# A change to a kernel

A Trainium2 kernel in raw Bass. Each change is traced through the code before it is run; then its result is given, and at the end why.

## The inputs

From the reference program:

~~~python
D_MODEL = 1024
BATCH = 1
SEQ = 1024
DEPTH = 1
HEAD_DIM = 64
SB_HEADS = 8
SB_WIDTH = SB_HEADS * HEAD_DIM
CONV_GROUPS = 4
CONV_WIDTH_CH = CONV_GROUPS * HEAD_DIM
MEM_HEADS = 4
MEM_WIDTH = MEM_HEADS * HEAD_DIM
MIX_WIDTH = SB_WIDTH + CONV_WIDTH_CH + MEM_WIDTH
N_MEM = 256
CONV_K = 3
SB_BLOCK = 128
EPS = 1e-6
SPLIT_POINTS = [
    SB_WIDTH,
    2 * SB_WIDTH,
    3 * SB_WIDTH,
    3 * SB_WIDTH + CONV_WIDTH_CH,
    3 * SB_WIDTH + 2 * CONV_WIDTH_CH,
    3 * SB_WIDTH + 3 * CONV_WIDTH_CH,
    3 * SB_WIDTH + 3 * CONV_WIDTH_CH + MEM_WIDTH,
]
PROJ_WIDTH = 3 * SB_WIDTH + 3 * CONV_WIDTH_CH + MEM_WIDTH + MIX_WIDTH
_first_inputs = first_inputs
_narrow_inputs = first_inputs
GRID_W = 64
CTX_LEN = 256
N_Q_HEADS = 8
N_KV_HEADS = 2
Q_GROUP = N_Q_HEADS // N_KV_HEADS
ATT_Q_W = N_Q_HEADS * HEAD_DIM
ATT_KV_W = N_KV_HEADS * HEAD_DIM
Q_BLOCK = 128
ROPE_THETA = 10000.0
ROPE_AXIS_DIM = HEAD_DIM // 2
HY_W = D_MODEL // 4
HY_ORDER = 2
HY_SHORT = 3
def setup_inputs(seed=0):
    out = dict(first_inputs(seed))
    for name, value in second_inputs(seed + 1).items():
        if name != "x":
            out[name + "_2"] = value
    for name, value in third_inputs(seed + 2).items():
        if name != "x":
            out[name + "_3"] = value
    return out
def setup_inputs(seed=0):
    import zlib
    import numpy as np
    out = dict(_drawn_inputs(seed))
    spreads = {}
    factors = {'ctx_2': 8.0,
     'c_ctx_2': 4.371,
     'norm1_g_2': 7.047,
     'norm2_g_2': 7.163,
     'q_gain_2': 8.0,
     'k_gain_2': 8.0,
     'hy_short_b_2': 8.0,
     'hy_f_b1_2': 7.163,
     'hy_f_b2_2': 6.294,
     'hy_f_freq_2': 8.0}
    for name, (base, spread) in spreads.items():
        noise = np.random.default_rng([zlib.crc32(name.encode()), seed]).standard_normal(out[name].shape)
        drawn = base * np.exp(spread * noise) if base else spread * noise
        out[name] = jnp.asarray(drawn.astype(out[name].dtype))
    for name, factor in factors.items():
        out[name] = (out[name] * factor).astype(out[name].dtype)
    return out
~~~

## The kernel

This version passes the check below. Parts that the changes do not touch are left out, as marked.

~~~python
from contextlib import ExitStack
import numpy as np
import concourse.bass as bass
from concourse import mybir
from concourse.bass import ds
F32 = mybir.dt.float32
I32 = mybir.dt.int32
U32 = mybir.dt.uint32
ALU = mybir.AluOpType
ACT = mybir.ActivationFunctionType
AX = mybir.AxisListType
P = 128
T = 1024
HALF = 512
D = 1024
KD = D // P
# ... lines 17 to 32 left out
    def sb(self, name, shape, dt=F32):
        return self.ctx.enter_context(self.nc.sbuf_tensor(f"{self.name}_{name}", shape, dt))
    def ps(self, name, shape):
        return self.ctx.enter_context(self.nc.psum_tensor(f"{self.name}_{name}", shape, F32))
    def sem(self, name):
        self.sems.append(self.nc.alloc_semaphore(f"{self.name}_{name}"))
        return self.sems[-1]
    def block(self):
        return self.ctx.enter_context(self.nc.Block())
# ... lines 42 to 56 left out
    rest = [(n // 2, n % 2, min(P, n_cols - n * P)) for n in range(2 * full_pairs, n_tiles)]
# ... lines 58 to 77 left out
        block = ph.block()
# ... lines 79 to 193 left out
def stream_gemm_phase(nc, name, w_dram, act_dram, out_dram):
    KC, N = act_dram.shape[0] // P, w_dram.shape[1]
    NT = N // P
# ... lines 197 to 204 left out
        loaded = [ph.sem(f"loaded{r}") for r in range(RING)]
        hi_ready, w_lo_ready = ph.sem("hi_ready"), ph.sem("w_lo_ready")
        x_lo_ready = [ph.sem(f"x_lo_ready{h}") for h in range(2)]
        summed, copied, stored = ph.sem("summed"), ph.sem("copied"), ph.sem("stored")
        block = ph.block()
# ... lines 210 to 238 left out
        def _(pool):
            for c in range(KC):
                r, s = c % RING, c % 2
                pool.wait_ge(hi_ready, 2 * c + 2)
                nc.gpsimd.tensor_tensor(x_part[s][1][:, HALF:T], x_sb[r][:, HALF:T], x_part[s][0][:, HALF:T].bitcast(F32),
                                        ALU.subtract).then_inc(x_lo_ready[1], 1)
# ... lines 245 to 258 left out
        def _(act):
            act.wait_ge(summed, KC)
            for n in range(NT):
                for h in range(2):
                    nc.scalar.activation(out_sb[n][:, h * HALF:(h + 1) * HALF], acc[n][h][:, :], ACT.Copy).then_inc(copied, 1)
def transpose_phase(nc, name, ident, src_dram, dst, tokens):
    KC = src_dram.shape[1] // P
# ... lines 266 to 268 left out
        rows = [ph.sb(f"rows{s}", [P, KC * P]) for s in range(2)]
# ... lines 270 to 273 left out
        block = ph.block()
        @block.sync
        def _(sp):
            def load(i, s):
                sp.dma_start(rows[s][:, :], src_dram[ds((i * 2 + s) * P, P), :]).then_inc(rows_loaded[s], 16)
            for s in range(2):
                load(0, s)
            if pairs > 1:
                with sp.Fori(1, pairs) as i:
                    for s in range(2):
                        sp.wait_ge(turned_ready[s], i * NB)
                        load(i, s)
# ... lines 286 to 297 left out
        def _(dve):
            for s in range(2):
                dve.sem_inc(copied[s], NB)
            with dve.Fori(0, pairs) as i:
                for s in range(2):
                    for b in range(NB):
                        dve.wait_ge(turned_ready[s], i * NB + (b + 1))
                        nc.vector.tensor_copy(dst[:, 4 * b:4 * b + 4, ds((i * 2 + s) * P, P)],
                                              turned[s][b][:, :, :]).then_inc(copied[s], 1)
def norm_phase(nc, name, sum_matrix, src, dst, groups, g_vecs, tokens=T, scale_cols=None, shift_cols=None, src_dram=None,
               store_dram=None, eps=EPS, bound=ALU.add):
    chunks = [c for g, _ in groups for c in g]
    KC = len(chunks)
    SQUARES = 4
    halves = [(h, min(HALF, tokens - h)) for h in range(0, tokens, HALF)]
    with Phase(nc, name) as ph:
# ... lines 314 to 321 left out
        ln_ready, inv_ready, scaled, shifted = ph.sem("ln_ready"), ph.sem("inv_ready"), ph.sem("scaled"), ph.sem("shifted")
        stored = ph.sem("stored")
        block = ph.block()
# ... lines 325 to 397 left out
        def _(dve):
# ... lines 399 to 407 left out
            def finish(k):
# ... lines 409 to 412 left out
                for c in groups[g][0]:
                    if g_vecs:
                        nc.vector.scalar_tensor_tensor(out=dst[:, c, t0:t0 + tn], in0=src[:, c, t0:t0 + tn], scalar=gain[:, c:c + 1],
                                                       in1=inv[k % 2][:, 0:tn], op0=ALU.mult, op1=ALU.mult).then_inc(scaled, 1)
                    else:
                        nc.vector.tensor_tensor(dst[:, c, t0:t0 + tn], src[:, c, t0:t0 + tn], inv[k % 2][:, 0:tn],
                                                ALU.mult).then_inc(scaled, 1)
# ... lines 420 to 430 left out
def load_columns(eng, dst, vec, sem):
    eng.dma_start(dst, vec.rearrange("(c p) -> p c", p=P), allow_slow_non_contiguous=True).then_inc(sem, 16)
def attend_phase(nc, name, ident, n_heads, parts, v_src, out_dram, out_row0, dv, nk, scale, causal_mask=None):
    NQ, NB = T // P, nk // P
    TILES = 2 * NQ
# ... lines 436 to 438 left out
    def blocks(i):
        return i + 1 if causal_mask is not None else NB
    with Phase(nc, name) as ph:
# ... lines 442 to 449 left out
            vT_sb, v_sb = vT_sb * 2, v_sb * 2
        probs = [ph.sb(f"probs{b}", [P, nk]) for b in range(2)]
        probsT = [ph.sb(f"probsT{b}", [P, NB, P]) for b in range(2)]
        out_sb = [ph.sb(f"out{s}", [P, T]) for s in range(2)]
# ... lines 454 to 460 stand in the diff
        v_turned, v_ready = ph.sem("v_turned"), ph.sem("v_ready")
        scores_ready, top_ready, neg_ready = ph.sem("scores_ready"), ph.sem("top_ready"), ph.sem("neg_ready")
        probs_ready, inv_ready, divided = ph.sem("probs_ready"), ph.sem("inv_ready"), ph.sem("divided")
        turned_ready, turned_copied, o_ready = ph.sem("turned_ready"), ph.sem("turned_copied"), ph.sem("o_ready")
        o_copied, stored = ph.sem("o_copied"), [ph.sem(f"stored{s}") for s in range(2)]
        zeroed = ph.sem("zeroed")
        v_turns = [0] if v_one else [0, NQ - 1]
        block = ph.block()
# ... lines 469 to 471 left out
        def _(sp):
# ... lines 473 to 481 left out
            if pairs > 1:
                with sp.Fori(1, pairs) as pair:
                    sp.wait_ge(scores_ready, pair * TILES)
# ... lines 485 to 487 left out
        def _(pe):
            if any(narrow):
                pe.wait_ge(zeroed, 2 * sum(narrow))
            with pe.Fori(0, pairs) as pair:
                def score(j):
# ... lines 493 to 495 left out
                            pe.wait_ge(loaded[x], pair * (16 * NL) + 16 * NL)
                    if i == 0 and (s == 0 or not v_one):
                        if s == 1:
                            pe.wait_ge(turned_copied, pair * TILES + (j - 1))
# ... lines 500 to 518 stand in the diff
                    s, i = tiles[j]
                    pe.wait_ge(divided, pair * TILES + (j + 1))
                    if j >= 1:
                        pe.wait_ge(turned_copied, pair * TILES + j)
                    if j in v_turns:
                        pe.wait_ge(v_ready, pair * len(v_turns) + (v_turns.index(j) + 1))
                    for b in range(blocks(i)):
                        tr = nc.tensor.transpose(turned[:, b, :], probs[j % 2][:, b * P:(b + 1) * P], ident[:, :])
                    tr.then_inc(turned_ready, 1)
                def product(j):
                    s, i = tiles[j]
                    pe.wait_ge(turned_copied, pair * TILES + (j + 1))
                    if i % 4 == 0 and j >= 8:
                        pe.wait_ge(o_copied, pair * 4 + (j // 4 - 1))
                    for b in range(blocks(i)):
                        mm = nc.tensor.matmul(o_ps[i // 4][0:dv, (i % 4) * P:(i % 4 + 1) * P], v_sb[s][:, b, v0(s):v0(s) + dv],
                                              probsT[j % 2][:, b, :], start=(b == 0), stop=(b == blocks(i) - 1))
                    mm.then_inc(o_ready, 1)
                for j in range(TILES + 2):
                    if j < TILES:
                        score(j)
                    if 1 <= j <= TILES:
# ... lines 541 to 545 left out
        def _(dve):
            with dve.Fori(0, pairs) as pair:
                def inverse(j):
                    dve.wait_ge(probs_ready, pair * TILES + (j + 1))
                    nc.vector.reciprocal(inv[j % 2][:, :], total[j % 2][:, :]).then_inc(inv_ready, 1)
                def maximum(j):
                    s, i = tiles[j]
                    if i == 0 and (s == 0 or not v_one):
# ... lines 554 to 560 stand in the diff
                    s, i = tiles[j]
                    dve.wait_ge(turned_ready, pair * TILES + (j + 1))
                    if j >= 2:
                        dve.wait_ge(o_ready, pair * TILES + (j - 1))
                    nc.vector.tensor_copy(probsT[j % 2][:, 0:blocks(i), :], turned[:, 0:blocks(i), :]).then_inc(turned_copied, 1)
                for j in range(TILES + 1):
                    if j >= 1:
                        inverse(j - 1)
                    if j < TILES:
# ... lines 570 to 573 left out
        def _(act):
            for s in range(2):
                act.sem_inc(stored[s], 16)
            with act.Fori(0, pairs) as pair:
                def leave(g):
                    s, h = g // 2, g % 2
                    act.wait_ge(o_ready, pair * TILES + 4 * (g + 1))
# ... lines 581 to 585 left out
                        act.dma_start(out_dram[ds((pair * 2 + s) * dv + out_row0, dv), :], out_sb[s][0:dv, :]).then_inc(stored[s], 16)
                for j in range(TILES + 2):
                    if j < TILES:
                        act.wait_ge(neg_ready, pair * TILES + (j + 1))
# ... lines 590 to 596 stand in the diff
                                             scale=inv[j % 2][:, :]).then_inc(divided, 1)
                    if j >= 5 and (j - 5) % 4 == 0:
                        leave((j - 5) // 4)
            for s in range(2):
                act.wait_ge(stored[s], 16 * pairs + 16)
        @block.gpsimd
        def _(pool):
            for n in range(len(parts)):
                if narrow[n]:
                    for s in range(2):
                        h = 64 * (1 - s)
                        nc.gpsimd.memset(q_sb[s][n][h:h + 64, :], 0.0).then_inc(zeroed, 1)
def stick_phase(nc, name, ident, strict, neg_future, neg_upper, neg_ones, qT, kT, vT, out_dram, n_heads):
# ... lines 610 to 614 left out
    def col0(j):
# ... lines 616 to 623 left out
    with Phase(nc, name) as ph:
# ... lines 625 to 637 left out
        zeroed, loaded, scaled = ph.sem("zeroed"), ph.sem("loaded"), ph.sem("scaled")
# ... lines 639 to 642 left out
        o_copied, stored = ph.sem("o_copied"), [ph.sem(f"stored{s}") for s in range(2)]
        block = ph.block()
# ... lines 645 to 794 left out
        loaded = ph.sem("loaded")
        block = ph.block()
        @block.sync
        def _(sp):
            for dst, src in pairs:
                sp.dma_start(dst, src).then_inc(loaded, 16)
            sp.wait_ge(loaded, 16 * len(pairs))
def short_conv_phase(nc, name, n_pairs, src, gate_before, gate_after, w, b, left, out):
    n_chunks = 2 * n_pairs
    with Phase(nc, name) as ph:
        taps, bias = ph.sb("taps", [P, n_chunks, 3]), ph.sb("bias", [P, n_chunks])
        z = [ph.sb(f"z{s}", [P, T + 2]) for s in range(2)]
        before = [ph.sb(f"before{s}", [P, T]) for s in range(2)]
        after = [ph.sb(f"after{s}", [P, T]) for s in range(2)]
        acc = [ph.sb(f"acc{s}", [P, T]) for s in range(2)]
        coef_loaded, padded = ph.sem("coef_loaded"), ph.sem("padded")
        loaded, used = [ph.sem(f"loaded{s}") for s in range(2)], [ph.sem(f"used{s}") for s in range(2)]
        stored, done = [ph.sem(f"stored{s}") for s in range(2)], ph.sem("done")
        block = ph.block()
# ... lines 814 to 835 left out
        def _(dve):
            for s in range(2):
                if left:
                    nc.vector.memset(z[s][:, 0:left], 0.0).then_inc(padded, 1)
                if left < 2:
                    nc.vector.memset(z[s][:, left + T:], 0.0).then_inc(padded, 1)
            dve.wait_ge(padded, 2 * ((left > 0) + (left < 2)))
# ... lines 843 to 845 left out
            with dve.Fori(0, n_pairs) as i:
                for s in range(2):
# ... lines 848 to 858 left out
                    link(nc.vector.tensor_scalar(acc[s][:, :], z[s][:, 0:T], tap(0), bias[:, ds(i * 2 + s, 1)],
# ... lines 860 to 865 left out
                    dve.sem_inc(used[s], 1)
        @block.scalar
        def _(act):
            with act.Fori(0, n_pairs) as i:
                for s in range(2):
                    act.wait_ge(used[s], i + 1)
# ... lines 872 to 906 stand in the diff
def rope_phase(nc, name, rot, src, chunks, cos, sin, dst_rows):
    steps = [(n, c, h) for n, c in enumerate(chunks) for h in range(2)]
    with Phase(nc, name) as ph:
        moved = [ph.ps(f"moved{b}", [P, HALF]) for b in range(2)]
        sin_part = [ph.sb(f"sin_part{b}", [P, HALF]) for b in range(2)]
        cos_part = [ph.sb(f"cos_part{b}", [P, HALF]) for b in range(2)]
        out = [ph.sb(f"out{n}", [P, T]) for n in range(len(chunks))]
        moved_ready, parts_ready, out_ready, stored = ph.sem("moved_ready"), ph.sem("parts_ready"), ph.sem("out_ready"), ph.sem("stored")
        block = ph.block()
        @block.tensor
        def _(pe):
            for j, (n, c, h) in enumerate(steps):
                if j >= 2:
                    pe.wait_ge(parts_ready, 2 * (j - 1))
                nc.tensor.matmul(moved[j % 2][:, :], rot[:, :], src[:, c, h * HALF:(h + 1) * HALF], start=True,
                                 stop=True).then_inc(moved_ready, 1)
        @block.vector
        def _(dve):
            for j, (n, c, h) in enumerate(steps):
                t = slice(h * HALF, (h + 1) * HALF)
                if j >= 2:
                    dve.wait_ge(out_ready, j - 1)
                nc.vector.tensor_tensor(cos_part[j % 2][:, :], src[:, c, t], cos[:, t], ALU.mult).then_inc(parts_ready, 1)
# ... lines 930 to 934 left out
        def _(sp):
            for n in range(len(chunks)):
                sp.wait_ge(out_ready, 2 * n + 2)
                rows = dst_rows[n]
                sp.dma_start(rows, out[n][0:rows.shape[0], :]).then_inc(stored, 16)
            sp.wait_ge(stored, 16 * len(chunks))
def mod_phase(nc, name, ident, c_rows, w_mod, b_mod, cols):
    N = w_mod.shape[1]
    n_pairs = N // HALF // 2
    w_view = w_mod.rearrange("(c p) n -> p c n", p=P)
    with Phase(nc, name) as ph:
        cond, sig, silu = ph.sb("cond", [P, KD, 2]), ph.sb("sig", [P, KD, 2]), ph.sb("silu", [P, KD, 2])
        w_sb = [ph.sb(f"w{s}", [P, KD, HALF]) for s in range(2)]
        bias = [ph.sb(f"bias{s}", [2, HALF]) for s in range(2)]
        rows = [ph.sb(f"rows{s}", [2, HALF]) for s in range(2)]
        acc = [ph.ps(f"acc{s}", [2, HALF]) for s in range(2)]
        turned = [ph.ps(f"turned{s}", [P, 4, 2]) for s in range(2)]
        cond_loaded, sig_ready, silu_ready = ph.sem("cond_loaded"), ph.sem("sig_ready"), ph.sem("silu_ready")
        loaded, acc_ready = [ph.sem(f"loaded{s}") for s in range(2)], [ph.sem(f"acc_ready{s}") for s in range(2)]
        rows_ready, turned_ready = [ph.sem(f"rows_ready{s}") for s in range(2)], [ph.sem(f"turned_ready{s}") for s in range(2)]
        cols_ready = [ph.sem(f"cols_ready{s}") for s in range(2)]
        block = ph.block()
# ... lines 957 to 972 left out
        def _(act):
            act.wait_ge(cond_loaded, 32)
            nc.scalar.activation(sig[:, :, :], cond[:, :, :], ACT.Sigmoid).then_inc(sig_ready, 1)
        @block.tensor
        def _(pe):
            pe.wait_ge(silu_ready, 1)
            with pe.Fori(0, n_pairs) as i:
                for s in range(2):
                    pe.wait_ge(loaded[s], i * 48 + 48)
                    pe.wait_ge(cols_ready[s], i + 1)
                    for c in range(KD):
                        mm = nc.tensor.matmul(acc[s][:, :], silu[:, c, :], w_sb[s][:, c, :], start=(c == 0), stop=(c == KD - 1))
# ... lines 985 to 1009 left out
    for _ in range(2):
# ... lines 1011 to 1027 left out
def filter_phase(nc, name, ones, featsT, w1, b1, w2, b2, w3, freq, decay, decay_back, even, odd, inv_norm):
    F, E = w1.shape[1], w1.shape[0]
    NT = T // P
    with Phase(nc, name) as ph:
# ... lines 1032 to 1042 left out
        loaded, pre_ready, done, hidden_ready = ph.sem("loaded"), ph.sem("pre_ready"), ph.sem("done"), ph.sem("hidden_ready")
        decay_loaded, taps_ready = [ph.sem(f"decay_loaded{s}") for s in range(2)], ph.sem("taps_ready")
        filt_ready, size_ready, summed, pair_ready = ph.sem("filt_ready"), ph.sem("size_ready"), ph.sem("summed"), ph.sem("pair_ready")
        block = ph.block()
# ... lines 1047 to 1082 left out
        def _(dve):
# ... lines 1084 to 1093 left out
            for i in range(NT):
# ... lines 1095 to 1103 left out
                nc.vector.tensor_tensor(odd[:, i, :], filt[i % 2][0][:, :], filt[i % 2][1][:, :], ALU.subtract).then_inc(pair_ready, 1)
# ... lines 1105 to 1119 left out
def spectrum_phase(nc, name, z_dram, h_dram, col0, inv_norm, y_dram):
    C = z_dram.shape[1]
    K = T // P
    with Phase(nc, name) as ph:
        z = [ph.sb(f"z{d}", [P, K, C]) for d in range(2)]
# ... lines 1125 to 1138 stand in the diff
            sp.wait_ge(stored, 32)
# ... lines 1140 to 1150 stand in the diff
            tt(y[0][:, :, :], prod[0][:, :, :], prod[1][:, :, :], ALU.subtract).then_inc(ready, 1)
            dve.wait_ge(ready, 1)
            tt(prod[0][:, :, :], z[0][:, :, :], f[1][:, :, :], ALU.mult).then_inc(prods, 1)
            tt(prod[1][:, :, :], z[1][:, :, :], f[0][:, :, :], ALU.mult).then_inc(prods, 1)
            dve.wait_ge(prods, 4)
            tt(y[1][:, :, :], prod[0][:, :, :], prod[1][:, :, :], ALU.add).then_inc(ready, 1)
def skip_gate_phase(nc, name, y_rows, z_rows, g_rows, d_vec, out_rows, chunks=2):
    with Phase(nc, name) as ph:
        y, z, g = ph.sb("y", [P, chunks, T]), ph.sb("z", [P, chunks, T]), ph.sb("g", [P, chunks, T])
        dcol = ph.sb("dcol", [P, chunks])
        loaded, summed, ready, stored = ph.sem("loaded"), ph.sem("summed"), ph.sem("ready"), ph.sem("stored")
        block = ph.block()
        @block.sync
        def _(sp):
            for dst, src in ((y, y_rows), (z, z_rows), (g, g_rows)):
                sp.dma_start(dst[:, :, :], src.rearrange("(c p) t -> p c t", p=P)).then_inc(loaded, 16)
            load_columns(sp, dcol[:, :], d_vec, loaded)
            sp.wait_ge(ready, chunks)
            sp.dma_start(out_rows.rearrange("(c p) t -> p c t", p=P), y[:, :, :]).then_inc(stored, 16)
            sp.wait_ge(stored, 16)
        @block.vector
        def _(dve):
            dve.wait_ge(loaded, 64)
            for c in range(chunks):
                nc.vector.scalar_tensor_tensor(out=y[:, c, :], in0=z[:, c, :], scalar=dcol[:, c:c + 1], in1=y[:, c, :],
                                               op0=ALU.mult, op1=ALU.add).then_inc(summed, 1)
            for c in range(chunks):
                dve.wait_ge(summed, c + 1)
                nc.vector.tensor_tensor(y[:, c, :], y[:, c, :], g[:, c, :], ALU.mult).then_inc(ready, 1)
def merge_phase(nc, name, branches, w_dram, gates, dst):
    KC = D // P
    spans, at = [], 0
    for rows in branches:
        spans.append((at, at + rows.shape[0] // P))
        at = spans[-1][1]
    NBR = len(branches)
    w_view = w_dram.rearrange("(c p) n -> p c n", p=P)
    n_pairs = KC // 2
    with Phase(nc, name) as ph:
        acts = ph.sb("acts", [P, KC, T])
        w_sb = [ph.sb(f"w{s}", [P, KC, P]) for s in range(2)]
        gate = [ph.sb(f"gate{s}", [P, NBR, T]) for s in range(2)]
        acc = [[ph.ps(f"acc{b}{h}", [P, HALF]) for h in range(2)] for b in range(NBR)]
        prod = [ph.sb(f"prod{b}", [P, T]) for b in range(NBR)]
        acts_loaded, loaded = ph.sem("acts_loaded"), [ph.sem(f"loaded{s}") for s in range(2)]
        gate_ready = [ph.sem(f"gate_ready{s}") for s in range(2)]
        acc_ready, prods, summed, tile_done = ph.sem("acc_ready"), ph.sem("prods"), ph.sem("summed"), ph.sem("tile_done")
        block = ph.block()
# ... lines 1199 to 1213 left out
        def _(act):
            with act.Fori(0, n_pairs) as i:
                for s in range(2):
                    act.wait_ge(loaded[s], i * (16 * (NBR + 1)) + 16 * (NBR + 1))
                    nc.scalar.activation(gate[s][:, :, :], gate[s][:, :, :], ACT.Sigmoid).then_inc(gate_ready[s], 1)
        @block.tensor
        def _(pe):
            pe.wait_ge(acts_loaded, 16 * NBR)
            with pe.Fori(0, n_pairs) as i:
                for s in range(2):
                    pe.wait_ge(loaded[s], i * (16 * (NBR + 1)) + 16 * (NBR + 1))
                    for b, (c0, c1) in enumerate(spans):
                        for h in range(2):
                            pe.wait_ge(prods, (i * 2 + s) * (2 * NBR) + (2 * b + h + 1))
                            for c in range(c0, c1):
                                mm = nc.tensor.matmul(acc[b][h][:, :], w_sb[s][:, c, :], acts[:, c, h * HALF:(h + 1) * HALF],
# ... lines 1230 to 1252 left out
def route_phase(nc, name, ident, iota_row, iota_col, hT, w_router, h_dram, token_of_slot, weight_of_slot):
    NT, E = T // P, N_EXPERTS
    with Phase(nc, name) as ph:
        w_sb = ph.sb("w", [P, KD, E])
        top, total, inv = ph.sb("top", [P, NT]), ph.sb("total", [P, NT]), ph.sb("inv", [P, NT])
# ... lines 1258 to 1266 left out
        slot_ready, slotT_ready, stored = ph.sem("slot_ready"), ph.sem("slotT_ready"), [ph.sem(f"stored{b}") for b in range(2)]
# ... lines 1268 to 1276 left out
        block = ph.block()
        @block.sync
        def _(sp):
            sp.dma_start(w_sb[:, :, :], w_router.rearrange("(c p) e -> p c e", p=P)).then_inc(w_loaded, 16)
            for t in range(NT):
                sp.wait_ge(turned_copied, 2 * t + 2)
                sp.dma_start(h_dram[t * P:(t + 1) * P, :], h_rows[t % 2][:, :]).then_inc(stored[t % 2], 16)
            for b in range(2):
                sp.wait_ge(stored[b], 16 * (NT // 2))
# ... lines 1286 to 1371 left out
def expert_phase(nc, name, ident, h_dram, token_of_slot, weight_of_slot, w_gate, w_up, w_down, sums_dram):
    E, NT = N_EXPERTS, T // P
# ... lines 1374 to 1380 left out
        rows = ph.sb("rows", [P, D])
        xg_hi, xg_lo = ph.sb("xg_hi", [P, KD, P], F32R), ph.sb("xg_lo", [P, KD, P], F32R)
        sig = [ph.sb(f"sig{b}", [P, HALF]) for b in range(2)]
# ... lines 1384 to 1391 left out
        loaded = [ph.sem(f"loaded{r}") for r in range(RING)]
# ... lines 1393 to 1397 left out
        sig_ready, prod_ready, act_ready, turned_ready = (ph.sem("sig_ready"), ph.sem("prod_ready"), ph.sem("act_ready"),
                                                          ph.sem("turned_ready"))
        act_hi_ready, actT_ready, y_free, y_ready = (ph.sem("act_hi_ready"), ph.sem("actT_ready"), ph.sem("y_free"),
                                                     ph.sem("y_ready"))
        block = ph.block()
# ... lines 1403 to 1612 left out
def add_turned_phase(nc, name, ident, src_dram, gain, x):
    NT = T // P
    with Phase(nc, name) as ph:
        rows = [ph.sb(f"rows{s}", [P, D]) for s in range(2)]
        turned = [[ph.ps(f"turned{s}{b}", [P, 4, P]) for b in range(2)] for s in range(2)]
        loaded = [ph.sem(f"loaded{s}") for s in range(2)]
        turned_ready, added = ph.sem("turned_ready"), ph.sem("added")
        block = ph.block()
        @block.sync
        def _(sp):
            for t in range(NT):
                if t >= 2:
                    sp.wait_ge(turned_ready, 2 * (t - 1))
                sp.dma_start(rows[t % 2][:, :], src_dram[t * P:(t + 1) * P, :]).then_inc(loaded[t % 2], 16)
# ... lines 1627 to 1638 left out
        def _(dve):
            for t in range(NT):
                for f in range(KD):
                    dve.wait_ge(turned_ready, 2 * t + f // 4 + 1)
                    out = x[:, f, t * P:(t + 1) * P]
                    nc.vector.scalar_tensor_tensor(out=out, in0=turned[t % 2][f // 4][:, f % 4, :], scalar=gain[:, f:f + 1],
                                                   in1=out, op0=ALU.mult, op1=ALU.add).then_inc(added, 1)
def angle_phase(nc, name, positions, freq_col, cos, sin):
    with Phase(nc, name) as ph:
        pos = ph.sb("pos", [P, T], I32)
        posf, turns, freq = ph.sb("posf", [P, T]), ph.sb("turns", [P, T]), ph.sb("freq", [P, 1])
        loaded, done, ready = ph.sem("loaded"), ph.sem("done"), ph.sem("ready")
        block = ph.block()
        @block.sync
        def _(sp):
            sp.dma_start(pos[:, :], positions.to_broadcast([P, T])).then_inc(loaded, 16)
            sp.dma_start(freq[:, :], freq_col).then_inc(loaded, 16)
# ... lines 1656 to 1666 left out
        @block.scalar
        def _(act):
            for n, out in enumerate((sin, cos)):
                act.wait_ge(done, 3 + 7 * (n + 1))
# ... lines 1671 to 1722 stand in the diff
NCH = T // CHUNK
def lora_phase(nc, name, x_rows, w_in_a, w_in_b, bias_a, bias_b, sig_a, sig_b):
    with Phase(nc, name) as ph:
        x = ph.sb("x", [P, T])
        w = [ph.sb(f"w{n}", [P, RW]) for n in range(2)]
        bias = [ph.sb(f"bias{n}", [P, RC]) for n in range(2)]
        acc = [ph.ps(f"acc{b}", [P, HALF]) for b in range(4)]
        zeroed, loaded, x_ready, acc_ready, out_ready = (ph.sem("zeroed"), ph.sem("loaded"), ph.sem("x_ready"), ph.sem("acc_ready"),
                                                         ph.sem("out_ready"))
        block = ph.block()
        steps = [(n, c, h) for n in range(2) for c in range(RC) for h in range(2)]
        @block.sync
        def _(sp):
            sp.dma_start(x[:, :], x_rows).then_inc(loaded, 16)
            for n, (src, b) in enumerate(((w_in_a, bias_a), (w_in_b, bias_b))):
                sp.dma_start(w[n][64 * n:64 * n + 64, :], src).then_inc(loaded, 16)
                load_columns(sp, bias[n][:, :], b, loaded)
        @block.vector
        def _(dve):
            for n in range(2):
                nc.vector.memset(w[n][64 - 64 * n:128 - 64 * n, :], 0.0).then_inc(zeroed, 1)
        @block.scalar
        def _(act):
            act.wait_ge(loaded, 16 * 5)
            nc.scalar.activation(x[0:64, :], x[0:64, :], ACT.Tanh).then_inc(x_ready, 1)
            for j, (n, c, h) in enumerate(steps):
                act.wait_ge(acc_ready, j + 1)
                nc.scalar.activation((sig_a, sig_b)[n][:, c, h * HALF:(h + 1) * HALF], acc[j % 4][:, :], ACT.Sigmoid,
                                     bias=bias[n][:, c:c + 1]).then_inc(out_ready, 1)
        @block.tensor
        def _(pe):
            pe.wait_ge(x_ready, 1)
            pe.wait_ge(zeroed, 2)
            for j, (n, c, h) in enumerate(steps):
                if j >= 4:
                    pe.wait_ge(out_ready, j - 3)
                nc.tensor.matmul(acc[j % 4][:, :], w[n][:, c * P:(c + 1) * P], x[:, h * HALF:(h + 1) * HALF], start=True,
                                 stop=True).then_inc(acc_ready, 1)
def scale_rows_phase(nc, name, rows, vec, dst):
    C = len(rows)
    with Phase(nc, name) as ph:
        col = ph.sb("col", [P, C])
        loaded, ready = ph.sem("loaded"), ph.sem("ready")
        block = ph.block()
        @block.sync
        def _(sp):
            load_columns(sp, col[:, :], vec, loaded)
            for c in range(C):
                sp.dma_start(dst[:, c, :], rows[c]).then_inc(loaded, 16)
        @block.vector
        def _(dve):
            dve.wait_ge(loaded, 16 * (C + 1))
            for c in range(C):
                nc.vector.tensor_scalar(dst[:, c, :], dst[:, c, :], col[:, c:c + 1], None, ALU.mult).then_inc(ready, 1)
# ... lines 1777 to 1787 left out
        loaded = [ph.sem(f"loaded{s}") for s in range(2)]
        logs_ready, exps_ready, rk_ready, sums_ready = ph.sem("logs_ready"), ph.sem("exps_ready"), ph.sem("rk_ready"), ph.sem("sums_ready")
        out_ready, chunk_done, stored = ph.sem("out_ready"), ph.sem("chunk_done"), ph.sem("stored")
        block = ph.block()
        @block.sync
        def _(sp):
            for n, vec in enumerate((k_a, r_k)):
                load_columns(sp, cols[:, n, :], vec, cols_loaded)
            for c in range(RC):
                if c >= 2:
                    sp.wait_ge(chunk_done, c - 1)
                for n, dst in enumerate((r, k, v)):
                    sp.dma_start(dst[c % 2][:, :], ps_rows(n * RC + c)).then_inc(loaded[c % 2], 16)
# ... lines 1801 to 1853 left out
        def _(pe):
            for c in range(RC):
                pe.wait_ge(rk_ready, c + 1)
                if c:
                    pe.wait_ge(chunk_done, c)
                for h in range(2):
                    nc.tensor.matmul(sums[h][:, :], block_ones[:, :], k[c % 2][:, h * HALF:(h + 1) * HALF], start=True,
                                     stop=True).then_inc(sums_ready, 1)
# ... lines 1862 to 1887 left out
        loaded = [[ph.sem(f"loaded{g}{s}") for s in range(2)] for g in range(2)]
# ... lines 1889 to 1895 left out
        stored = [ph.sem(f"stored{s}") for s in range(2)]
        block = ph.block()
# ... lines 1898 to 2063 left out
    C = len(rows)
# ... lines 2065 to 2067 left out
        loaded, sums_ready, ready = ph.sem("loaded"), ph.sem("sums_ready"), ph.sem("ready")
        block = ph.block()
        @block.sync
        def _(sp):
            for c in range(C):
                sp.dma_start(dst[:, c, :], rows[c]).then_inc(loaded, 16)
        @block.tensor
        def _(pe):
            pe.wait_ge(loaded, 16 * C)
            for j, (c, h) in enumerate(steps):
                if j >= 2:
                    pe.wait_ge(ready, j - 1)
                nc.tensor.matmul(sums[j % 2][:, :], block_ones[:, :], dst[:, c, h * HALF:(h + 1) * HALF], start=True,
                                 stop=True).then_inc(sums_ready, 1)
        @block.vector
        def _(dve):
            dve.wait_ge(loaded, 16 * C)
            for j, (c, h) in enumerate(steps):
                part = dst[:, c, h * HALF:(h + 1) * HALF]
                dve.wait_ge(sums_ready, j + 1)
                nc.vector.scalar_tensor_tensor(out=part, in0=sums[j % 2][:, :], scalar=-1.0 / 64, in1=part, op0=ALU.mult,
                                               op1=ALU.add).then_inc(ready, 1)
# ... lines 2090 to 2092 left out
        block = ph.block()
        @block.vector
        def _(dve):
            for c in range(dst.shape[1]):
                nc.vector.tensor_tensor(dst[:, c, :], dst[:, c, :], other[:, c, :], ALU.add).then_inc(done, 1)
# ... lines 2098 to 2101 left out
        rows = [ph.sb(f"rows{b}", [P, D]) for b in range(2)]
        turned_ready, copied, stored = ph.sem("turned_ready"), ph.sem("copied"), [ph.sem(f"stored{b}") for b in range(2)]
        block = ph.block()
        @block.tensor
        def _(pe):
            for g in range(groups):
                t, f0 = g // 2, 4 * (g % 2)
                if g >= 4:
                    pe.wait_ge(copied, g - 3)
                for b in range(4):
                    tr = nc.tensor.transpose(turned[g % 4][:, b, :], x[:, f0 + b, t * P:(t + 1) * P], ident[:, :])
                tr.then_inc(turned_ready, 1)
        @block.vector
        def _(dve):
            for g in range(groups):
                t, f0 = g // 2, 4 * (g % 2)
                if t >= 2:
                    dve.wait_ge(stored[t % 2], 16 * (t // 2))
                dve.wait_ge(turned_ready, g + 1)
                nc.vector.tensor_copy(rows[t % 2][:, f0 * P:(f0 + 4) * P].rearrange("p (b n) -> p b n", b=4),
                                      turned[g % 4][:, :, :]).then_inc(copied, 1)
        @block.sync
        def _(sp):
            for t in range(T // P):
                sp.wait_ge(copied, 2 * t + 2)
                sp.dma_start(out_dram[t * P:(t + 1) * P, :], rows[t % 2][:, :]).then_inc(stored[t % 2], 16)
            for b in range(2):
                sp.wait_ge(stored[b], 16 * (T // P // 2))
# ... lines 2130 to 2155 left out
    ident, ones = C["ident"], C["ones"]
# ... lines 2157 to 2184 left out
    ident, ones, block_ones = C["ident"], C["ones"], C["block_ones"]
# ... lines 2186 to 2245 left out
    ident, ones, W = C["ident"], C["ones"], 256
# ... lines 2247 to 2271 left out
    ident, ones, block_ones = C["ident"], C["ones"], C["block_ones"]
# ... lines 2273 to 2282 left out
        ps = scratch("shifted3", 3 * 512 + P)
# ... lines 2284 to 2298 left out
            loaded = l.sem("loaded")
            block = l.block()
            @block.sync
            def _(sp):
                load_columns(sp, ln_bias[:, :], A["rw_ln_b_3"][0], loaded)
                sp.wait_ge(loaded, 16)
# ... lines 2305 to 2317 left out
    ident, ones = C["ident"], C["ones"]
# ... lines 2319 to 2345 left out
        C = {n: squares[:, j, :] for j, n in enumerate(SQUARE_CONSTANTS)}
# ... lines 2347 to 2371 left out
    odd = np.pi * (2 * t[None, :] + 1) * t[:, None] / (2 * T)
# ... lines 2373 to 2386 left out
    ph = np.outer(t, t) % T * (2 * np.pi / T)
# ... lines 2388 to 2403 left out
~~~

## The check

Each version is built for the chip and then run in the instruction-level simulator with its race detector on. The run must end, and the outputs must be finite and agree with the reference within bounds. A version can fail by a data race, a semaphore race, a deadlock, NaN or inf, wrong values, a read of memory that it has not written, or a refusal by the build. The simulator fills memory that was never written with NaN and refuses most reads of bytes that still belong to an earlier tile. The race detector takes semaphore waits and drains, with what follows from them, as order. Queue order serves between TensorE's matmuls and transposes, except in the row-tile case below; on another engine it does not order a compute instruction's write after an earlier compute instruction's read, whatever the distance. It also counts as data races, when nothing orders them, two engines on one PSUM bank and 32-partition quadrant, reads included; two matmuls from different row tiles of one tiling mode into one bank and quadrant; and two Pool instructions in which different Q7 cores both read or both write the same 16 partitions, the cores being counted from each operand's start partition. A wait on an engine's compute instruction covers its earlier compute instructions. Most reads of SBUF or PSUM bytes last written under another tensor's name are refused, padding included.

## Change 1, to the kernel above

~~~diff
--- before.py
+++ after.py
@@ -454,7 +454,8 @@
         top, neg_top = [ph.sb(f"top{b}", [P, 1]) for b in range(2)], [ph.sb(f"neg_top{b}", [P, 1]) for b in range(2)]
         total, inv = [ph.sb(f"total{b}", [P, 1]) for b in range(2)], [ph.sb(f"inv{b}", [P, 1]) for b in range(2)]
         NSB = -(-nk // HALF)
-        scores = ph.ps("scores", [P, NSB * HALF])
+        SB = 2 if 3 * NSB + 2 <= 8 else 1
+        scores = [ph.ps(f"scores{b}", [P, NSB * HALF]) for b in range(SB)]
         turned = ph.ps("turned", [P, NSB * 4, P])
         o_ps = [ph.ps(f"o{h}", [P, HALF]) for h in range(2)]
         loaded = [ph.sem(f"loaded{s}") for s in range(2)]
@@ -500,19 +501,19 @@
                         for b in range(NB):
                             tr = nc.tensor.transpose(turned[:, b, :], vT_sb[s][:, b * P:(b + 1) * P], ident[:, :])
                         tr.then_inc(v_turned, 1)
-                    if j >= 1:
-                        pe.wait_ge(probs_ready, pair * TILES + j)
+                    if j >= SB:
+                        pe.wait_ge(probs_ready, pair * TILES + (j - SB + 1))
                     nb = blocks(i)
                     for b0 in range(0, nb, 4):
                         bn = min(4, nb - b0)
                         diagonal = causal_mask is not None and b0 + bn == nb
                         for n in range(len(parts)):
-                            mm = nc.tensor.matmul(scores[:, b0 * P:(b0 + bn) * P],
+                            mm = nc.tensor.matmul(scores[j % SB][:, b0 * P:(b0 + bn) * P],
                                                   q_sb[s][n][:, i * P:(i + 1) * P],
                                                   k_sb[s][n][:, b0 * P:(b0 + bn) * P],
                                                   start=(n == 0), stop=(n == len(parts) - 1 and not diagonal))
                         if diagonal:
-                            mm = nc.tensor.matmul(scores[:, (nb - 1) * P:nb * P], ident[:, :], causal_mask[:, :],
+                            mm = nc.tensor.matmul(scores[j % SB][:, (nb - 1) * P:nb * P], ident[:, :], causal_mask[:, :],
                                                   start=False, stop=True)
                     mm.then_inc(scores_ready, 1)
                 def turn(j):
@@ -554,7 +555,7 @@
                         dve.wait_ge(v_turned, pair * len(v_turns) + (s + 1))
                         nc.vector.tensor_copy(v_sb[s][:, :, :], turned[:, 0:NB, :]).then_inc(v_ready, 1)
                     dve.wait_ge(scores_ready, pair * TILES + (j + 1))
-                    nc.vector.reduce_max(top[j % 2][:, :], scores[:, 0:blocks(i) * P], AX.X).then_inc(top_ready, 1)
+                    nc.vector.reduce_max(top[j % 2][:, :], scores[j % SB][:, 0:blocks(i) * P], AX.X).then_inc(top_ready, 1)
                     dve.wait_ge(top_ready, pair * TILES + (j + 1))
                     nc.vector.tensor_scalar(neg_top[j % 2][:, :], top[j % 2][:, :], -scale, None, ALU.mult).then_inc(neg_ready, 1)
                 def copy(j):
@@ -590,7 +591,7 @@
                         if j >= 2:
                             act.wait_ge(turned_ready, pair * TILES + (j - 1))
                         n = blocks(tiles[j][1]) * P
-                        nc.scalar.activation(probs[j % 2][:, 0:n], scores[:, 0:n], ACT.Exp, bias=neg_top[j % 2][:, :],
+                        nc.scalar.activation(probs[j % 2][:, 0:n], scores[j % SB][:, 0:n], ACT.Exp, bias=neg_top[j % 2][:, :],
                                              scale=scale, accum_out=total[j % 2][:, :]).then_inc(probs_ready, 1)
                         act.wait_ge(inv_ready, pair * TILES + (j + 1))
                         nc.scalar.activation(probs[j % 2][:, 0:n], probs[j % 2][:, 0:n], ACT.Copy,
@@ -872,35 +873,36 @@
                     act.dma_start(out(i * 2 + s), acc[s][:, :]).then_inc(stored[s], 16)
             for s in range(2):
                 act.wait_ge(stored[s], 16 * n_pairs + 16)
-def gate_phase(nc, name, y, gate_rows, n_pairs=KD // 2):
-    with Phase(nc, name) as ph:
-        gate = [ph.sb(f"gate{s}", [P, T]) for s in range(2)]
-        sig = [ph.sb(f"sig{s}", [P, T]) for s in range(2)]
-        loaded, sig_ready = [ph.sem(f"loaded{s}") for s in range(2)], [ph.sem(f"sig_ready{s}") for s in range(2)]
-        silu, used = ph.sem("silu"), [ph.sem(f"used{s}") for s in range(2)]
-        block = ph.block()
-        @block.sync
-        def _(sp):
-            for s in range(2):
+def gate_phase(nc, name, y, gate_rows, n_chunks=KD):
+    SLOTS = 4
+    with Phase(nc, name) as ph:
+        gate = [ph.sb(f"gate{s}", [P, T]) for s in range(SLOTS)]
+        sig = [ph.sb(f"sig{s}", [P, T]) for s in range(SLOTS)]
+        loaded, sig_ready = [ph.sem(f"loaded{s}") for s in range(SLOTS)], [ph.sem(f"sig_ready{s}") for s in range(SLOTS)]
+        silu, used = ph.sem("silu"), [ph.sem(f"used{s}") for s in range(SLOTS)]
+        block = ph.block()
+        @block.sync
+        def _(sp):
+            for s in range(SLOTS):
                 sp.dma_start(gate[s][:, :], gate_rows(s)).then_inc(loaded[s], 16)
-            with sp.Fori(1, n_pairs) as i:
-                for s in range(2):
+            with sp.Fori(1, n_chunks // SLOTS) as i:
+                for s in range(SLOTS):
                     sp.wait_ge(used[s], i)
-                    sp.dma_start(gate[s][:, :], gate_rows(i * 2 + s)).then_inc(loaded[s], 16)
+                    sp.dma_start(gate[s][:, :], gate_rows(i * SLOTS + s)).then_inc(loaded[s], 16)
         @block.scalar
         def _(act):
-            with act.Fori(0, n_pairs) as i:
-                for s in range(2):
+            with act.Fori(0, n_chunks // SLOTS) as i:
+                for s in range(SLOTS):
                     act.wait_ge(loaded[s], i * 16 + 16)
                     nc.scalar.activation(sig[s][:, :], gate[s][:, :], ACT.Sigmoid).then_inc(sig_ready[s], 1)
         @block.vector
         def _(dve):
-            with dve.Fori(0, n_pairs) as i:
-                for s in range(2):
+            with dve.Fori(0, n_chunks // SLOTS) as i:
+                for s in range(SLOTS):
                     dve.wait_ge(sig_ready[s], i + 1)
                     nc.vector.tensor_tensor(gate[s][:, :], gate[s][:, :], sig[s][:, :], ALU.mult).then_inc(silu, 1)
-                for s in range(2):
-                    rows = y[:, ds(i * 2 + s, 1), :]
+                for s in range(SLOTS):
+                    rows = y[:, ds(i * SLOTS + s, 1), :]
                     dve.wait_ge(silu, i * 2 + (s + 1))
                     nc.vector.tensor_tensor(rows, rows, gate[s][:, :].rearrange("p (o t) -> p o t", o=1),
                                             ALU.mult).then_inc(used[s], 1)
@@ -1125,14 +1127,17 @@
         f = [ph.sb(f"f{d}", [P, K, C]) for d in range(2)]
         prod = [ph.sb(f"prod{d}", [P, K, C]) for d in range(2)]
         y = [ph.sb(f"y{d}", [P, K, C]) for d in range(2)]
-        loaded, scaled, prods, ready, stored = ph.sem("loaded"), ph.sem("scaled"), ph.sem("prods"), ph.sem("ready"), ph.sem("stored")
+        loaded = [ph.sem(f"loaded{n}") for n in range(4)]
+        scaled, prods, ready, stored = ph.sem("scaled"), ph.sem("prods"), ph.sem("ready"), ph.sem("stored")
         block = ph.block()
         @block.sync
         def _(sp):
             for d in range(2):
                 rows = slice(d * T, (d + 1) * T)
-                sp.dma_start(f[d][:, :, :], h_dram[rows, col0:col0 + C].rearrange("(c p) n -> p c n", p=P)).then_inc(loaded, 16)
-                sp.dma_start(z[d][:, :, :], z_dram[rows, :].rearrange("(c p) n -> p c n", p=P)).then_inc(loaded, 16)
+                sp.dma_start(f[d][:, :, :], h_dram[rows, col0:col0 + C].rearrange("(c p) n -> p c n", p=P)).then_inc(loaded[d], 16)
+            for d in range(2):
+                rows = slice(d * T, (d + 1) * T)
+                sp.dma_start(z[d][:, :, :], z_dram[rows, :].rearrange("(c p) n -> p c n", p=P)).then_inc(loaded[2 + d], 16)
             for d in range(2):
                 sp.wait_ge(ready, d + 1)
                 sp.dma_start(y_dram[d * T:(d + 1) * T, :].rearrange("(c p) n -> p c n", p=P), y[d][:, :, :]).then_inc(stored, 16)
@@ -1140,11 +1145,13 @@
         @block.vector
         def _(dve):
             tt = nc.vector.tensor_tensor
-            dve.wait_ge(loaded, 64)
             for d in range(2):
+                dve.wait_ge(loaded[d], 16)
                 for c in range(K):
                     tt(f[d][:, c, :], f[d][:, c, :], inv_norm[:, col0:col0 + C], ALU.mult).then_inc(scaled, 1)
             dve.wait_ge(scaled, 2 * K)
+            for d in range(2):
+                dve.wait_ge(loaded[2 + d], 16)
             tt(prod[0][:, :, :], z[0][:, :, :], f[0][:, :, :], ALU.mult).then_inc(prods, 1)
             tt(prod[1][:, :, :], z[1][:, :, :], f[1][:, :, :], ALU.mult).then_inc(prods, 1)
             dve.wait_ge(prods, 2)
@@ -1671,52 +1678,53 @@
                 nc.scalar.activation(out[:, :], out[:, :], ACT.Sin).then_inc(ready, 1)
             act.wait_ge(ready, 2)
 def token_shift_phase(nc, name, n_chunks, src, mu, out):
-    n_pairs, odd = n_chunks // 2, n_chunks % 2
+    SLOTS = 4
+    n_turns, rest = n_chunks // SLOTS, n_chunks % SLOTS
     with Phase(nc, name) as ph:
         mix = ph.sb("mix", [P, n_chunks])
-        p = [ph.sb(f"p{s}", [P, T + 1]) for s in range(2)]
-        diff = [ph.sb(f"diff{s}", [P, T]) for s in range(2)]
+        p = [ph.sb(f"p{s}", [P, T + 1]) for s in range(SLOTS)]
+        diff = [ph.sb(f"diff{s}", [P, T]) for s in range(SLOTS)]
         mix_loaded, padded = ph.sem("mix_loaded"), ph.sem("padded")
-        loaded, diff_ready = [ph.sem(f"loaded{s}") for s in range(2)], [ph.sem(f"diff_ready{s}") for s in range(2)]
-        ready, stored = [ph.sem(f"ready{s}") for s in range(2)], [ph.sem(f"stored{s}") for s in range(2)]
+        loaded, diff_ready = [ph.sem(f"loaded{s}") for s in range(SLOTS)], [ph.sem(f"diff_ready{s}") for s in range(SLOTS)]
+        ready, stored = [ph.sem(f"ready{s}") for s in range(SLOTS)], [ph.sem(f"stored{s}") for s in range(SLOTS)]
         block = ph.block()
         def turns(eng, body):
-            with eng.Fori(0, n_pairs) as i:
-                for s in range(2):
+            with eng.Fori(0, n_turns) as i:
+                for s in range(SLOTS):
                     body(i, s)
-            if odd:
-                body(n_pairs, 0)
+            for s in range(rest):
+                body(n_turns, s)
         @block.sync
         def _(sp):
             load_columns(sp, mix[:, :], mu, mix_loaded)
             def load(i, s):
                 sp.wait_ge(ready[s], i + 1)
-                sp.dma_start(p[s][:, 1:], src(i * 2 + s)).then_inc(loaded[s], 16)
+                sp.dma_start(p[s][:, 1:], src(i * SLOTS + s)).then_inc(loaded[s], 16)
             turns(sp, load)
         @block.vector
         def _(dve):
-            for s in range(2):
+            for s in range(SLOTS):
                 nc.vector.memset(p[s][:, 0:1], 0.0).then_inc(padded, 1)
                 dve.sem_inc(ready[s], 1)
                 dve.sem_inc(stored[s], 16)
-            dve.wait_ge(padded, 2)
+            dve.wait_ge(padded, SLOTS)
             dve.wait_ge(mix_loaded, 16)
             def body(i, s):
                 dve.wait_ge(loaded[s], i * 16 + 16)
                 dve.wait_ge(stored[s], i * 16 + 16)
                 nc.vector.tensor_tensor(diff[s][:, :], p[s][:, 0:T], p[s][:, 1:], ALU.subtract).then_inc(diff_ready[s], 1)
                 dve.wait_ge(diff_ready[s], i + 1)
-                nc.vector.scalar_tensor_tensor(out=diff[s][:, :], in0=diff[s][:, :], scalar=mix[:, ds(i * 2 + s, 1)],
+                nc.vector.scalar_tensor_tensor(out=diff[s][:, :], in0=diff[s][:, :], scalar=mix[:, ds(i * SLOTS + s, 1)],
                                                in1=p[s][:, 1:], op0=ALU.mult, op1=ALU.add).then_inc(ready[s], 1)
             turns(dve, body)
         @block.scalar
         def _(act):
             def store(i, s):
                 act.wait_ge(ready[s], i + 2)
-                act.dma_start(out(i * 2 + s), diff[s][:, :]).then_inc(stored[s], 16)
+                act.dma_start(out(i * SLOTS + s), diff[s][:, :]).then_inc(stored[s], 16)
             turns(act, store)
-            for s in range(2):
-                act.wait_ge(stored[s], 16 * (n_pairs + 1) + 16 * (odd and s == 0))
+            for s in range(SLOTS):
+                act.wait_ge(stored[s], 16 * (n_turns + 1) + 16 * (s < rest))
 RW = 512
 RC = RW // P
 CHUNK = 64
~~~

### Trace

1. Hunks in order.
 - attend, allocation: `scores` becomes a list of `SB` PSUM tensors, with `SB = 2 if 3 * NSB + 2 <= 8 else 1`.
 - attend, PE: the wait on `probs_ready` moves to lag `SB`, and the matmuls write `scores[j % SB]`.
 - attend, DVE: `reduce_max` reads `scores[j % SB]`.
 - attend, ACT: the Exp reads `scores[j % SB]`.
 - gate_phase: `gate`, `sig`, `loaded`, `sig_ready` and `used` go from 2 to 4 slots, with `n_chunks // SLOTS` trips. `silu` stays one semaphore.
 - spectrum: one `loaded` becomes four, the loads are reordered, and the waits are split.
 - token_shift: 2 slots become 4, and the `odd` tail becomes a `rest` tail.

2. attend, PSUM. For nk = 1024, NSB = 2, so scores take 2 x 2 banks, `turned` 2 and `o_ps` 2, 8 in all. That is the 8 banks which the Trainium skill's PSUM page gives. For nk = 256, NSB = 1 and the sum is 2 + 1 + 2 = 5. Lines 442 to 449 are left out, and they could hold PSUM only if another tensor were declared there. The printed sum fits.

3. attend, reuse of scores with SB = 2. Can score(2) overwrite `scores[0]` too early? It waits `pair * TILES + (j - SB + 1)`, which is 1 in pair 0, so Exp(0) is done. Exp(0) waited on neg_ready 1, which follows the reduce_max of tile 0. A middle trip, j = 9, waits for 8, so Exp(7) is done, and 7 and 9 share slot 1. The last, j = 15, waits for 15, so Exp(13) is done.
 In the next pair, score(0) and score(1) carry no probs_ready wait. PE has already run turn(15) of the previous pair, whose line is `pe.wait_ge(divided, pair * TILES + (j + 1))`, that is 16. The divided copy of tile 15 follows Exp(15) on ACT, and a wait on it covers the earlier ACT compute instructions. Both slots are free, which closes this.

4. attend, small buffers that the old lag of one protected. `neg_top[j % 2]` is written by maximum(j) and was read by Exp(j-2). maximum(j) waits for scores_ready j+1, and PE issued score(j) after probs_ready j-1, so Exp(j-2) is done. `top[j % 2]` was read by the negation of j-2, which Exp(j-2) waited on through neg_ready, so the same chain covers the DVE write after read. `total[j % 2]` is written by Exp(j) after ACT waited on inv_ready for j-1, which covers reciprocal(j-2). `inv[j % 2]` is written after probs_ready j+1, and ACT's divide of j-2 stands before Exp(j). All hold at lag two.

5. attend, banks. PE writing scores[1] while DVE or ACT reads scores[0] touches different banks, since each tensor spans whole 2 KiB banks. With SB = 1 the wait is `j - 1 + 1 = j`, as before. The V transposes at j = 8 still wait on `turned_copied` for j - 1 = 7, which covers every turn issued so far, turn(0) to turn(6). No collision arises.

6. gate_phase, loads. With the default n_chunks = KD = 8 there are 2 trips. SP loads slots 0 to 3, then for i = 1 waits `used[s]` at 1 and loads chunks 4 to 7. `used[s]` rises with the final product of trip 0, which read `gate[s]`. That product sits after the silu multiplication which read `sig[s]`, so ACT's second write of `sig[s]`, after loaded 32, is ordered too.

7. gate_phase, `silu`. Each trip of DVE now issues four multiplications into `gate[s]`, each with `.then_inc(silu, 1)`. The consumers wait `dve.wait_ge(silu, i * 2 + (s + 1))`. Does the constant match four increments a trip?
 Trip 0: the waits are 1, 2, 3, 4 and the increments give 1 to 4, so each consumer waits for its own slot.
 Trip 1: the increments give 5, 6, 7, 8, so the needed values are 5 to 8. The waits are 2+1 = 3, 4, 5, 6. silu has been at least 4 since the end of trip 0, so s = 0 and s = 1 pass at once. s = 2 waits for 5, which proves only gate[0], and s = 3 waits for 6, which proves only gate[0] and gate[1]. Every consumer of trip 1 therefore reads a `gate[s]` whose write it has not waited on.

8. Does anything else order those reads? Between the multiplication that writes gate[0] and the product that reads it stand three DVE multiplications and waits on `sig_ready[1..3]`, which come from ACT. These show that ACT finished, not that this DVE write landed. No drain stands there, and `used` comes after the read. The Trainium skill's VectorE page says that the pipeline drain between operations does not make a same-engine read after write safe. It also reports that one intervening operation removed the stale read in a measurement; that is an observation on silicon, while the detector takes semaphore waits and drains as order. The pair write gate[0], read gate[0] in trip 1 is unordered. In-order evaluation might still give right numbers, so the visible failure is the race itself.

9. gate_phase, can `silu` be a semaphore race? Only DVE increments it, by the multiplications in order, so each threshold has a definite increment. It is a wait on a value too low, not an ambiguous one.

10. spectrum. `loaded[0]` and `loaded[1]` are f and `loaded[2]`, `loaded[3]` are z, each raised once by 16. f[d] is scaled only after `loaded[d]`, the products run after `scaled` 2*K and both z waits, and nothing reads z earlier. It closes.

11. token_shift. For 13 chunks, `scratch("shifted3", 3 * 512 + P)` suggests n_turns = 3 and rest = 1. `ready[s]` starts at 1; load(i) waits i+1 and the body raises it. `stored[s]` starts at 16, body(i) waits 16i+16, and the end value is 64 for s = 1 to 3 and 80 for s = 0. The end wait is 16*4 plus 16 when s < 1, so 64 and 80. `padded` gets four increments and is waited at 4. mix is indexed 0 to 12. SBUF grows by about 16 KiB in this phase and in gate_phase; the totals cannot be formed from the printed lines.

12. Weighing. The attend, spectrum and token_shift changes hold on the printed lines. The fault is the stale `i * 2` in gate_phase: in its second trip the four products read `gate[s]` with no wait that covers the multiplications just issued. It is present on every schedule once a second trip runs, which the default of 8 chunks gives; the callers are left out. The forecast is that the detector reports a data race on `gate`, between two VectorE instructions.

Verdict before the run: it fails with a data race (chance of passing: 7 in 100).

### Result

The version failed with a data race.

~~~text
RaceCondition: Single-core race (core 0)
READ(b1_gate_gate0) without proper synchronization with prior op WRITE(b1_gate_gate0) which is DVE instruction #472, but this READ is only synchronized with DVE instructions through #471.
Prior Instruction I-3128 : DVE TensorTensor wait:S[b1_gate_sig_ready0]>=R[DVE_tmp_3125] out=[dt.float32@b1_gate_gate0_set:[[1024, 128], [1, 1024]]] in=[dt.float32@b1_gate_gate0_set:[[1024, 128], [1, 1024]], dt.float32@b1_gate_sig0_set:[[1024, 128], [1, 1024]]] op=AluOpType.mult  update:S[b1_gate_silu]++1
Current Instruction I-3140 : DVE TensorTensor out=[dt.float32@b1_hT_set:R[DVE_tmp_3147][[8192, 128], [1, 1024]]] in=[dt.float32@b1_hT_set:R[DVE_tmp_3147][[8192, 128], [1, 1024]], dt.float32@b1_gate_gate0_set:[[1024, 128], [1, 1024]]] op=AluOpType.mult  update:S[b1_gate_used0]++1
~~~

## Trying a fix

Step 7 found this fault. READ(b1_gate_gate0) by I-3140 is the trip-1 product, and the unproven WRITE is I-3128, DVE #472. Its wait `silu` at 3 is already met by trip 0's four increments; #472 raises `silu` to 5. The stride must be `SLOTS`.

~~~diff
--- before.py
+++ after.py
@@ -904,5 +904,5 @@
                 for s in range(SLOTS):
                     rows = y[:, ds(i * SLOTS + s, 1), :]
-                    dve.wait_ge(silu, i * 2 + (s + 1))
+                    dve.wait_ge(silu, i * SLOTS + (s + 1))
                     nc.vector.tensor_tensor(rows, rows, gate[s][:, :].rearrange("p (o t) -> p o t", o=1),
                                             ALU.mult).then_inc(used[s], 1)
~~~

With the stride `SLOTS`, trip 1 waits for 5 to 8, exactly the counts its four multiplications give, so each product follows the write of its own `gate[s]`. No semaphore, tensor or increment is added, and the largest wait, 8, is reached. The remaining risk is a second fault that the first one hid: the SBUF total was accepted by the build, but the later phases with `SLOTS` or `SB` had perhaps not all run. Chance of passing: 88 in 100.

The patched version passed the check.

The run bears out the cause: with only that wait changed the check passes; the patched version was not run on a chip. The patch cures the fault with no more order than the products need and gives up no part of the change. That 8 is the largest wait rests on the default `n_chunks`, since the callers are left out.

## Why change 1 failed

The rule is the check's: semaphore waits and drains, with what follows from them, are order, and between compute instructions outside TensorE queue order alone is not. A VectorE read of a tensor that VectorE has just written therefore needs a wait or a drain that covers that write, directly or by what follows from it. Before the change two slots added two to `silu` a trip, and the stride `i * 2` agreed with them.

For a chip, the Trainium skill's VectorE page says that the pipeline drain does not make a same-engine read after write safe, yet reports that one intervening operation removed the stale read. Three stand between here, so harm is unclear.

The trace in hindsight. Step 7 decided it, and step 8 correctly left the `gate[0]` pair unordered. One number in step 3 is false: at j = 15 the wait `j - SB + 1` is for 14, not 15; 14 is what shows that Exp(13) is done, so the step's conclusion stands.

Step 2 left lines 442 to 449 open, step 11 took 13 chunks from the `scratch` size and formed no space total, and step 12 assumed the default of 8 chunks because the callers are left out. The race shows that a second trip did run. The patched version differs from the failing one only in the wait, so its pass settles the bank and space doubts for this check; the attend, spectrum and token_shift changes passed with it, though none was tested alone.

To carry over. When the slot count of a loop changes, recompute every wait on a semaphore shared by all slots: the stride per trip must equal the increments per trip, unless another wait or an explicit drain already gives the order, and the second trip shows a stale stride that the first hides.
